# A change to a kernel

A Trainium2 kernel in raw Bass. Each change is traced through the code before it is run; then its result is given, and at the end why.

## The inputs

From the reference program:

~~~python
D_MODEL = 1024
BATCH = 1
SEQ = 512
DEPTH = 1
NORM_EPS = 1e-6
NEG_INF = -1e30
TOP_BONUS = 1e9
NUM_BUCKETS = 32
T5_MAX_DISTANCE = 128
NSA_HEADS = 8
NSA_KV_GROUPS = 2
NSA_HEAD_DIM = 64
CMP_LEN = 32
CMP_STRIDE = 16
SEL_BLOCK = 64
SEL_TOPK = 16
WINDOW = 512
NSA_Q_BLOCK = 128
NSA_WIDTH = NSA_HEADS * NSA_HEAD_DIM
NSA_KV_WIDTH = NSA_KV_GROUPS * NSA_HEAD_DIM
N_NSA_BRANCH = 3
GLA_HEADS = 4
GLA_KEY_DIM = 64
GLA_VAL_DIM = 128
GLA_GATE_RANK = 16
GLA_GATE_TAU = 16.0
GLA_CHUNK = 64
MOBA_HEADS = 8
MOBA_HEAD_DIM = 64
MOBA_BLOCK = 256
MOBA_TOPK = 3
MOBA_Q_BLOCK = 32
MOBA_WIDTH = MOBA_HEADS * MOBA_HEAD_DIM
N_BRANCHES = 3
FFN_HIDDEN = ((8 * D_MODEL + 3 * 256 - 1) // (3 * 256)) * 256
D_IN = sum(SPLIT_SIZES)
kernel_name = 'hybrid_nsa_gla_moba_block'
_drawn_inputs = setup_inputs
def setup_inputs(seed: int = 0) -> dict:
    key = jax.random.key(seed)
    ks = jax.random.split(key, 22)
    L, dk = DEPTH, NSA_HEAD_DIM
    def nrm(k, shape, scale):
        return jax.random.normal(k, shape, jnp.float32) * scale
    return {
        'x': nrm(ks[0], (BATCH, SEQ, D_MODEL), 1.0),
        'rel_bias': nrm(ks[1], (NUM_BUCKETS, NSA_HEADS + MOBA_HEADS), 0.2),
        'norm_mix_pre': 1.0 + nrm(ks[2], (L, D_MODEL), 0.02),
        'norm_mix_post': 1.0 + nrm(ks[3], (L, D_MODEL), 0.02),
        'norm_ffn_pre': 1.0 + nrm(ks[4], (L, D_MODEL), 0.02),
        'norm_ffn_post': 1.0 + nrm(ks[5], (L, D_MODEL), 0.02),
        'w_in': nrm(ks[6], (L, D_MODEL, D_IN), D_MODEL ** -0.5),
        'nsa_pe_k': nrm(ks[7], (L, CMP_LEN, dk), 0.1),
        'nsa_pe_v': nrm(ks[8], (L, CMP_LEN, dk), 0.1),
        'nsa_cmp_k_w1': nrm(ks[9], (L, CMP_LEN * dk, dk), (CMP_LEN * dk) ** -0.5),
        'nsa_cmp_k_w2': nrm(ks[10], (L, dk, dk), dk ** -0.5),
        'nsa_cmp_v_w1': nrm(ks[11], (L, CMP_LEN * dk, dk), (CMP_LEN * dk) ** -0.5),
        'nsa_cmp_v_w2': nrm(ks[12], (L, dk, dk), dk ** -0.5),
        'gla_gate_w2': nrm(ks[13], (L, GLA_GATE_RANK, GLA_HEADS * GLA_KEY_DIM), GLA_GATE_RANK ** -0.5),
        'gla_gate_b': nrm(ks[14], (L, GLA_HEADS * GLA_KEY_DIM), 0.1),
        'gla_norm': 1.0 + nrm(ks[15], (L, GLA_VAL_DIM), 0.02),
        'w_branch_a': nrm(ks[16], (L, NSA_WIDTH, D_MODEL), NSA_WIDTH ** -0.5),
        'w_branch_b': nrm(ks[17], (L, GLA_HEADS * GLA_VAL_DIM, D_MODEL), (GLA_HEADS * GLA_VAL_DIM) ** -0.5),
        'w_branch_c': nrm(ks[18], (L, MOBA_WIDTH, D_MODEL), MOBA_WIDTH ** -0.5),
        'w_out': nrm(ks[19], (L, D_MODEL, D_MODEL), D_MODEL ** -0.5),
        'w_ffn_in': nrm(ks[20], (L, D_MODEL, 2 * FFN_HIDDEN), D_MODEL ** -0.5),
        'w_ffn_out': nrm(ks[21], (L, FFN_HIDDEN, D_MODEL), FFN_HIDDEN ** -0.5),
    }
def setup_inputs(seed=0):
    import zlib
    import numpy as np
    out = dict(_drawn_inputs(seed))
    spreads = {}
    factors = {'norm_mix_post': 3.635,
     'norm_ffn_pre': 3.462,
     'norm_ffn_post': 16.234,
     'nsa_pe_k': 34.768,
     'gla_norm': 3.809,
     'rel_bias': 2.716,
     'nsa_pe_v': 4.48}
    for name, (base, spread) in spreads.items():
        noise = np.random.default_rng([zlib.crc32(name.encode()), seed]).standard_normal(out[name].shape)
        drawn = base * np.exp(spread * noise) if base else spread * noise
        out[name] = jnp.asarray(drawn.astype(out[name].dtype))
    for name, factor in factors.items():
        out[name] = (out[name] * factor).astype(out[name].dtype)
    return out
~~~

## The kernel

This version passes the check below. Parts that the changes do not touch are left out, as marked.

~~~python
from contextlib import ExitStack
import numpy as np
import concourse.bass as bass
from concourse import mybir
F32 = mybir.dt.float32
F32R = mybir.dt.float32r
BF16 = mybir.dt.bfloat16
U16 = mybir.dt.uint16
U8 = mybir.dt.uint8
ALU = mybir.AluOpType
ACT = mybir.ActivationFunctionType
AX = mybir.AxisListType
P = 128
SEQ, D = 512, 1024
NT = SEQ // P
KD = D // P
HID = 2816
NF = HID // P
EPS = 1e-6
MASKED = -1e30
CHUNK = 1024
RAW_SLOTS, SPLIT_SLOTS = 4, 2
A_Q, A_KC, A_VC, A_KS, A_VS, A_KW, A_VW, A_G = 0, 512, 640, 768, 896, 1024, 1152, 1280
B_Q, B_K, B_V, B_R, B_LR = 1304, 1560, 1816, 2328, 2840
# ... lines 25 to 34 left out
C_OUT = C_BR + N_GATES // 2
C_FIN = C_OUT + 8
C_FOUT = C_FIN + 2 * NF
# ... lines 38 to 80 left out
def program(nc, wpack, small_d, rows_d, mask_d, x_d, out_d):
    ctx = ExitStack()
    with ctx:
        def sem(name):
            return ctx.enter_context(nc.semaphore(name))
        bank = [ctx.enter_context(nc.psum_tensor(f"bank{i}", [P, 512], F32)) for i in range(8)]
# ... lines 87 to 91 left out
        wh = at(48, "w_hi", [P, SPLIT_SLOTS, CHUNK], F32R)
        wl = at(56, "w_lo", [P, SPLIT_SLOTS, CHUNK], F32R)
# ... lines 94 to 98 left out
        stat = at(69.5, "stat", [P, 96])
        minus_half = at(69.875, "minus_half", [P, 4])
        gsq = at(70, "gsq", [P, 512])
        headones = stat[:, 80:82]
# ... lines 103 to 118 left out
        xs = at(112, "xs", [P, NT, D])
# ... lines 120 to 156 left out
        xr = at(88, "xr", [P, NT, D])
        wpost = at(104, "wpost", [P, D])
        wfpre = at(108, "wfpre", [P, D])
        x1 = at(128, "x1", [P, NT, D])
        xn = at(144, "xn", [P, 2, D])
        junk = at(152, "junk", [P, 512])
        junk_x = at(154, "junk_x", [P, D])
        wfpost = at(160, "wfpost", [P, D])
        extra = {}
        for name, first, kib in (("out", C_OUT + 4, 72), ("gate0", C_FIN, 168), ("gate1", C_FIN + 2, 184)):
# ... lines 167 to 170 left out
        act = at(72, "act", [P, NF, SEQ])
        ash = at(116, "as_hi", [P, 2, SEQ], F32R)
        asl = at(120, "as_lo", [P, 2, SEQ], F32R)
        silu = at(124, "silu", [P, 2, SEQ])
        small_in, mask_in = sem("small_in"), sem("mask_in")
        x_in = [sem(f"x_in{t}") for t in range(NT)]
        xr_in, posts_in, wfpost_in, stored = sem("xr_in"), sem("posts_in"), sem("wfpost_in"), sem("stored")
# ... lines 178 to 180 left out
        w_used = sem("w_used")
# ... lines 182 to 208 left out
        bias_far, s_full, s_max, s_exp = sem("bias_far"), sem("s_full"), sem("s_max"), sem("s_exp")
        s_rcp, s_prob, t_full, pv_done = sem("s_rcp"), sem("s_prob"), sem("t_full"), sem("pv_done")
        t_hi, t_lo = sem("t_hi"), sem("t_lo")
        head_part, head_sum = sem("head_part"), sem("head_sum")
        head_hi, head_lo = sem("head_hi"), sem("head_lo")
        gl_copied, p_full = sem("gl_copied"), sem("p_full")
# ... lines 215 to 220 stand in the diff
        f_sig, f_free, a_hi, a_lo = sem("f_sig"), sem("f_free"), sem("a_hi"), sem("a_lo")
        z_full, z_sq, z_ms, z_rstd, out_ready = (sem("z_full"), sem("z_sq"), sem("z_ms"), sem("z_rstd"),
                                                 sem("out_ready"))
        block = ctx.enter_context(nc.Block())
        def landed(eng, slot, turn):
            eng.wait_ge(w_in[slot], 16 * (turn + 1))
# ... lines 227 to 231 left out
        def split_weights(c):
            return extra.get(c) or (wh[:, c % SPLIT_SLOTS, :], wl[:, c % SPLIT_SLOTS, :])
        def slot_free(eng, c):
            if c in (C_OUT + 4, C_OUT + 5, C_FIN, C_FIN + 1):
                eng.wait_ge(pv_done, len(UNITS))
            elif c in (C_FIN + 2, C_FIN + 3):
                eng.wait_ge(d_ml, KD)
            elif c in (C_OUT + 6, C_OUT + 7):
                eng.wait_ge(w_used, c - 3)
            elif c in (C_FIN + 4, C_FIN + 5):
                eng.wait_ge(w_used, C_OUT + 8)
            else:
                eng.wait_ge(w_used, c - SPLIT_SLOTS + 1)
        def single_out(eng, c):
            eng.wait_ge(s_free[SINGLE[c] % 2], SINGLE[c] // 2 + 1)
        def tile_done(eng, c, group, t):
            if t < NT - 1:
                eng.wait_ge(tm_done, 3 * group + t + 1)
            else:
                eng.wait_ge(w_used, c + 1)
        def y_part_done(eng, t, half):
            if 2 * t + half < 2 * NT - 1:
                eng.wait_ge(y_full, 2 * t + half + 1)
            else:
                eng.wait_ge(w_used, C_OUT + 8)
# ... lines 257 to 321 left out
        def attention_act(sa, hi):
            sa.wait_ge(near_out, 16)
            for u in range(STEPS):
# ... lines 325 to 349 left out
                if u % 4 == 1 and 0 <= u // 4 - 1 < N_GATES:
                    f = u // 4 - 1
                    sa.wait_ge(w_used, C_GATE + f + 1)
# ... lines 353 to 355 left out
                    hi(C_GATE + f + 2)
        def transposed_lo(ve, t):
            for half in range(2):
                ve.wait_ge(n_hi, 2 * t + half + 1)
                ve.tensor_tensor(hl[:, 4 * half:4 * half + 4, P * t:P * t + P],
                                 bank[4 * half + t][:, :].rearrange("p (k c) -> p k c", k=4),
                                 hh[:, 4 * half:4 * half + 4, P * t:P * t + P].bitcast(F32),
                                 ALU.subtract).then_inc(n_lo, 1)
        def compressed_scores(ve, link):
            aux_out(ve, "cbias")
            by_head = cmpb[:, :, :].rearrange("p q (a r) -> p (q a) r", a=2)
            for t in range(NT):
# ... lines 368 to 370 left out
                link(ve.tensor_tensor(mine, both[:, :, 0, :], by_head[:, :, 24 - 8 * t:56 - 8 * t], ALU.add))
                ve.tensor_tensor(mine, mine, both[:, :, 1, :], ALU.add).then_inc(tm_free[t], 1)
# ... lines 373 to 386 left out
            ve.tensor_tensor(pcs[:, :, :], pcs[:, :, :], cst[:, 3, :].unsqueeze(2).broadcast_to([P, 32, 32]),
                             ALU.mult).then_inc(cs_prob, 1)
        def attention_dve(ve, link, lo):
            ve.wait_ge(ob_out, 32)
            ve.wait_ge(near_out, 16)
            for u in range(STEPS):
                if u < len(UNITS):
# ... lines 394 to 401 left out
                    ve.tensor_tensor_reduce(probs(u), score_bank(u)[:, 0:n], fullb[:, k % 2, 512 - n:512],
                                            -1.0, 3e38, ALU.add, ALU.min, stat_of(u, 0)).then_inc(s_max, 1)
# ... lines 404 to 407 left out
                if u % 4 == 0 and 0 <= H < len(PASSES):
# ... lines 409 to 415 left out
                    else:
                        g = 3 * head_column(n) + (1 if br == "s" else 2)
                        link(ve.reciprocal(mine[:, 3, :], mine[:, 1, :]))
                        ve.tensor_tensor(mine[:, 2, :], mine[:, 3, :], gate[:, :, g], ALU.mult).then_inc(s_rcp, 1)
# ... lines 420 to 428 left out
                if n is not None:
                    part = head_rows(n)[0]
                    ve.wait_ge(head_part, n + 1)
                    ve.tensor_tensor(part, output_bank(n)[0:64, :], part, ALU.add).then_inc(head_sum, 1)
# ... lines 433 to 455 left out
        def attention_pe(te, mm, three):
# ... lines 457 to 462 left out
            for u in range(STEPS):
                if u < len(UNITS):
                    br, n, i = UNITS[u]
                    cols, m = slice(P * i, P * i + P), P * (i + 1)
# ... lines 467 to 471 left out
                    mm(score_bank(u)[:, 0:m], query(n)[:, cols], k2[:, 0:m], start=True, stop=False)
                    mm(score_bank(u)[:, 0:m], query(n)[:, cols], k1[:, 0:m], start=False, stop=True).then_inc(s_full, 1)
# ... lines 474 to 501 left out
                if u < len(UNITS):
# ... lines 503 to 509 left out
                    for k in (2 * r, 2 * r + 1):
                        last = three(gate_bank(f)[:, :], wh[:, c % 2, k * P:k * P + P], wl[:, c % 2, k * P:k * P + P],
                                     hh[:, k, :], hl[:, k, :], k == 0, k == KD - 1)
                    if r == UNITS_PER_GATE - 1:
                        last.then_inc(w_used, 1)
        @block.sync
        def _(sp):
# ... lines 517 to 593 left out
            sp.dma_start(xr[:, :, :], x_d.rearrange("(t p) d -> p t d", p=P)).then_inc(xr_in, 16)
            sp.dma_start(wpost[:, :], rows_d[0, :, :]).then_inc(posts_in, 16)
# ... lines 596 to 604 left out
            for c in range(C_OUT + RAW_SLOTS, C_FIN + 4 + RAW_SLOTS):
                fetch(c)
            first = C_FIN + 4 + RAW_SLOTS
            with sp.Fori(0, (N_CHUNKS - first) // RAW_SLOTS) as i:
                for j in range(RAW_SLOTS):
                    c = first + j
                    sp.wait_ge(w_lo_dve, i * RAW_SLOTS + (c - RAW_SLOTS + 1 - C_MERGE))
                    sp.dma_start(raw[:, c % RAW_SLOTS, :],
                                 wpack[bass.ds(i * RAW_SLOTS + c, 1), :, :].rearrange("o p n -> (o p) n")
                                 ).then_inc(w_in[c % RAW_SLOTS], 16)
            for c in range(first + (N_CHUNKS - first) // RAW_SLOTS * RAW_SLOTS, N_CHUNKS):
# ... lines 616 to 624 stand in the diff
            pool.memset(tri[:, :], 1.0 / 16).then_inc(zeros_ready, 1)
            pool.memset(minus_half[:, :], -0.5).then_inc(zeros_ready, 1)
            pool.memset(flip[:, :], 0.0).then_inc(zeros_ready, 1)
            pool.wait_ge(zeros_ready, 4)
            pool.affine_select(out=ident[:, :], in_=ident[:, :], compare_op=ALU.not_equal, fill=1.0, base=0,
                               pattern=[[-1, P]], channel_multiplier=1).then_inc(const_ready, 1)
# ... lines 631 to 637 left out
            for t in range(NT):
                pool.wait_ge(ms_ready, t + 1)
                pool.tensor_tensor(stat[:, 4 + t:5 + t], stat[:, t:t + 1], minus_half[:, 0:1], ALU.pow).then_inc(rstd_ready, 1)
            def lo(c):
                s, b = c % RAW_SLOTS, c % SPLIT_SLOTS
                n = WIDTH.get(STRAIGHT[c][0], CHUNK)
                landed(pool, s, c // RAW_SLOTS)
                pool.wait_ge(w_hi, c + 1)
                pool.tensor_tensor(wl[:, b, 0:n], raw[:, s, 0:n], wh[:, b, 0:n].bitcast(F32),
                                   ALU.subtract).then_inc(w_lo_pool, 1)
            def scale(u):
                n = P * (UNITS[u][2] + 1)
                pool.wait_ge(s_rcp, u // 4 + 1)
                pool.tensor_tensor(probs(u), probs(u), stat_of(u, 2).broadcast_to([P, n]), ALU.mult).then_inc(s_prob, 1)
# ... lines 652 to 655 left out
            lo(0)
            lo(1)
            for c in range(C_MERGE):
                if c + 2 < C_MERGE:
                    lo(c + 2)
# ... lines 661 to 663 left out
                if 0 <= k < NT:
                    pool.wait_ge(o_ms, k + 1)
                    pool.tensor_tensor(stat[:, 32 + 4 * k:36 + 4 * k], stat[:, 16 + 4 * k:20 + 4 * k],
# ... lines 667 to 675 left out
            def y_power(t):
                pool.wait_ge(y_ms, t + 1)
                pool.tensor_tensor(stat[:, 8 + t:9 + t], stat[:, 4 + t:5 + t], minus_half[:, 0:1],
                                   ALU.pow).then_inc(y_rstd, 1)
            def x_power(t):
                pool.wait_ge(x_ms, t + 1)
                pool.tensor_tensor(stat[:, 24 + t:25 + t], stat[:, 20 + t:21 + t], minus_half[:, 0:1],
# ... lines 683 to 686 left out
            for t in range(NT):
                pool.wait_ge(z_ms, t + 1)
                pool.tensor_tensor(stat[:, 40 + t:41 + t], stat[:, 36 + t:37 + t], minus_half[:, 0:1],
                                   ALU.pow).then_inc(z_rstd, 1)
        @block.scalar
        def _(sa):
            sa.dma_start(lmask[:, :, :], mask_d[:, :, :]).then_inc(mask_in, 16)
            def hi(c):
                s = c % RAW_SLOTS
                n = WIDTH.get(STRAIGHT[c][0], CHUNK) if c < C_MERGE else CHUNK
                landed(sa, s, c // RAW_SLOTS)
                if c >= SPLIT_SLOTS:
                    slot_free(sa, c)
                sa.activation(split_weights(c)[0][:, 0:n], raw[:, s, 0:n], ACT.Copy).then_inc(w_hi, 1)
            for i, t in enumerate((1, 3)):
                sa.wait_ge(x_in[t], 16)
                sa.activation(gr[:, 2 * i:2 * i + 2, :].rearrange("p a b -> p (a b)"), xs[:, t, :], ACT.Square,
                              accum_out=stat[:, 12 + t:13 + t]).then_inc(sq_act, 1)
            hi(0)
            sa.wait_ge(small_in, 16)
            for k in range(KD):
# ... lines 708 to 710 left out
                if k == 1:
                    hi(1)
# ... lines 713 to 715 left out
            for c in range(C_MERGE):
                kind, j = STRAIGHT[c]
                hi(c + 2)
                ps = single_bank(c) if c in SINGLE else None
                done = s_free[SINGLE[c] % 2] if c in SINGLE else None
                if c in SINGLE:
                    sa.wait_ge(w_used, c + 1)
# ... lines 723 to 743 left out
                elif kind == "br" and j == 3:
                    for t in range(NT):
                        tile_done(sa, c, 1, t)
                        sa.activation(gr[:, t, :], bank[t][:, :], ACT.Silu).then_inc(tm_free[t], 1)
# ... lines 748 to 809 left out
            attention_act(sa, hi)
            for s in range(N_GATES):
# ... lines 812 to 816 left out
                if s % 2 == 0 and s > 0:
                    hi(C_BR + s // 2 + 1)
# ... lines 819 to 821 left out
            for m in range(1, 8):
                hi(C_OUT + m)
            hi(C_FIN)
            hi(C_FIN + 1)
            def y_squares(t, half):
                y_part_done(sa, t, half)
                if 2 * t + half > 0:
                    sa.wait_ge(y_sq, 2 * t + half)
                sa.activation(junk[:, :], bank[4 * (1 - half) + t][:, :], ACT.Square,
                              accum_out=stat[:, 48 + 2 * t + half:49 + 2 * t + half]).then_inc(y_sq, 1)
            def x_squares(t):
                if t > 0:
                    sa.wait_ge(x_sq, t)
                sa.wait_ge(x1_ready, t + 1)
                sa.activation(junk_x[:, :], x1[:, t, :], ACT.Square,
                              accum_out=stat[:, 28 + t:29 + t]).then_inc(x_sq, 1)
            y_squares(0, 0)
            hi(C_FIN + 2)
            y_squares(0, 1)
            hi(C_FIN + 3)
            y_squares(1, 0)
            x_squares(0)
            y_squares(1, 1)
            y_squares(2, 0)
            x_squares(1)
            transposed_hi(sa, 0)
            y_squares(2, 1)
            y_squares(3, 0)
# ... lines 850 to 867 stand in the diff
                        if part == 1:
                            sa.wait_ge(w_used, i * 4 + C_FIN + 2 * f + 1)
                            sa.wait_ge(f_free, i * 2 + f + 1)
                            sa.activation(silu[:, f - 2, :], bank[2 * f - 4][:, :], ACT.Silu).then_inc(f_sig, 1)
                        sa.wait_ge(w_in[c % RAW_SLOTS], i * 16 + 16 * (c // RAW_SLOTS + 1))
                        sa.wait_ge(w_used, i * 4 + c - SPLIT_SLOTS + 1)
                        sa.activation(wh[:, c % 2, :], raw[:, c % RAW_SLOTS, :], ACT.Copy).then_inc(w_hi, 1)
            def act_hi(k):
                sa.wait_ge(f_free, k + 3)
# ... lines 877 to 886 stand in the diff
                    sa.wait_ge(w_used, i * 4 + c - 1)
                    sa.activation(ash[:, k % 2, :], act[:, bass.ds(i * 4 + k, 1), :].rearrange("p o n -> p (o n)"),
                                  ACT.Copy).then_inc(a_hi, 1)
                    sa.wait_ge(w_in[c % RAW_SLOTS], i * 16 + 16 * (c // RAW_SLOTS + 1))
                    sa.activation(wh[:, c % 2, :], raw[:, c % RAW_SLOTS, :], ACT.Copy).then_inc(w_hi, 1)
            for k in range(20, NF):
# ... lines 893 to 904 stand in the diff
            def link(ins):
                chain[0] += 1
                ins.then_inc(dchain, 1)
                ve.wait_ge(dchain, chain[0])
            def x_sum(t):
                ve.wait_ge(x_in[t], 16)
                link(ve.tensor_tensor_reduce(gv[:, t:t + 2, :].rearrange("p a b -> p (a b)"), xs[:, t, :],
                                             xs[:, t, :], 1.0, 0.0, ALU.mult, ALU.add, stat[:, 12 + t:13 + t]))
            def x_average(t):
                if t % 2:
                    ve.wait_ge(sq_act, t // 2 + 1)
                ve.tensor_scalar(stat[:, t:t + 1], stat[:, 12 + t:13 + t], 1.0 / D, EPS, ALU.mult,
                                 ALU.add).then_inc(ms_ready, 1)
            def x_scale(t):
                ve.wait_ge(rstd_ready, t + 1)
                ve.tensor_scalar(xs[:, t, :], xs[:, t, :], stat[:, 4 + t:5 + t], None, ALU.mult).then_inc(xn_ready, 1)
# ... lines 921 to 931 left out
            for k in range(KD):
                ve.wait_ge(h_hi, k + 1)
                ve.scalar_tensor_tensor(out=hl[:, k, :], in0=input_bank(k)[:, :], scalar=small[:, S_PRE + k:S_PRE + k + 1],
                                        in1=hh[:, k, :].bitcast(F32), op0=ALU.mult,
                                        op1=ALU.subtract).then_inc(h_lo, 1)
            def lo(c):
                high, low = split_weights(c)
                ve.wait_ge(w_hi, c + 1)
                ve.tensor_tensor(low, raw[:, c % RAW_SLOTS, :], high.bitcast(F32), ALU.subtract).then_inc(w_lo_dve, 1)
# ... lines 941 to 969 left out
            def gla_mul(l):
# ... lines 971 to 978 left out
                ve.tensor_tensor(z[:, :, 0, :], z[:, :, 0, :], level_view(gk[:, :], s)[:, :, 0, :],
                                 ALU.mult).then_inc(z_ready, 1)
                for odd in range(2):
                    rows = slice(64 * odd, 64 * odd + 64)
                    later = "p (g n u s) -> p g n u s"
                    ve.tensor_tensor(qblock[rows, l % 2, :, odd, :].rearrange("p g (n s) -> p g n s", s=s),
                                     zz[rows, l % 2, :].rearrange(later, g=8, u=2, s=s)[:, :, :, 1, :],
                                     gq[rows, :].rearrange(later, g=8, u=2, s=s)[:, :, :, 1, :],
                                     ALU.mult).then_inc(z_ready, 1)
# ... lines 988 to 1009 left out
            for c in range(C_MERGE):
# ... lines 1011 to 1013 left out
                if kind == "agl":
                    aux_full(ve, "gates")
                    g2 = gate[:, :, :].rearrange("p t g -> p (t g)")
                    ve.tensor_scalar(g2, aux_bank("gates")[:, 0:96], 1.0, None, ALU.add).then_inc(aux_free[0], 1)
                    aux_out(ve, "gates")
                    ve.reciprocal(g2, g2).then_inc(gate_ready, 1)
                elif kind in ("kc", "vc"):
                    kv = 0 if kind == "kc" else 1
                    ve.wait_ge(w_used, c + 1)
# ... lines 1023 to 1026 left out
                    for odd, g in KX_PARTS:
                        dst, src = kx_part(kxl, ps, kv, odd, g)
                        ins = ve.tensor_tensor(dst, src, kx_part(kxh, ps, kv, odd, g)[0].bitcast(F32), ALU.subtract)
                    ins.then_inc(done, 1)
                elif kind in ("w1k", "w1v"):
                    kv = 0 if kind == "w1k" else 1
                    ve.wait_ge(w_used, c + 1)
                    link(ve.tensor_copy(ghid[:, 4, kv:kv + 1], ps[0:64, 64:65]))
                    ve.tensor_scalar(ghid[:, 0, 64 * kv:64 * kv + 64], ps[0:64, 0:64], ghid[:, 4, kv:kv + 1], None,
                                     ALU.add).then_inc(done, 1)
                elif kind in ("ks", "kw", "aq", "cq", "ck"):
                    order = [x for x in STRAIGHT if x[0] in ("ks", "kw", "aq", "cq", "ck")]
                    first, second, factor = stacked(kind, j)
                    for half, (hi_, lo_, of) in enumerate((first, second)):
                        ve.wait_ge(s_hi, 8 + 2 * order.index((kind, j)) + half + 1)
                        ins = ve.scalar_tensor_tensor(out=lo_, in0=of(ps), scalar=factor, in1=hi_.bitcast(F32),
                                                      op0=ALU.mult, op1=ALU.subtract)
                    ins.then_inc(done, 1)
# ... lines 1045 to 1054 left out
                if c == 2:
                    for k in range(2):
                        aux_full(ve, f"z{k}")
                        ve.tensor_tensor(gz[:, 512 * k:512 * k + 512].rearrange("p (t n) -> p t n", t=2),
                                         aux_bank(f"z{k}")[:, :].rearrange("p (t n) -> p t n", t=2),
                                         small[:, S_GB:S_GB + 256].unsqueeze(1).broadcast_to([P, 2, 256]),
                                         ALU.add).then_inc(aux_free[AUX_AT[f"z{k}"] % 2], 1)
# ... lines 1062 to 1071 left out
                if c == 12:
                    ve.tensor_tensor(gz[:, :], gq[:, :], gk[:, :], ALU.mult).then_inc(qk_ready, 1)
                    gla_pick(6)
                    for odd in range(2):
                        link(ve.memset(headones[:, odd:odd + 1], 0.0))
                        ve.memset(headones[64 * odd:64 * odd + 64, odd:odd + 1], 1.0).then_inc(qk_ready, 1)
                    link(ve.memset(state[:, :, :], 0.0))
                if c == 13:
# ... lines 1080 to 1084 left out
                    ve.tensor_tensor(zz[:, 0, :], zz[:, 0, :], gk[:, :], ALU.mult).then_inc(kd_ready, 1)
                    ve.tensor_tensor(zz[:, 1, :], zz[:, 1, :], gq[:, :], ALU.mult).then_inc(kd_ready, 1)
                if 15 <= c < 19:
                    t = c - 15
                    if t < 3:
                        aux_full(ve, f"s{t}")
                        ps_s = aux_bank(f"s{t}")[:, :].rearrange("p (a n) -> p a n", a=2)
                        own = [(slice(64 * odd, 64 * odd + 64), p, slice(P * odd, P * odd + P))
# ... lines 1093 to 1095 left out
                        for rows, p, cols in own:
                            if t == 0:
                                ins = ve.tensor_copy(state[rows, p, cols], ps_s[rows, p, cols])
                            else:
                                ins = ve.scalar_tensor_tensor(out=state[rows, p, cols], in0=state[rows, p, cols],
                                                              scalar=ebl[rows, 4 * p + t:4 * p + t + 1],
                                                              in1=ps_s[rows, p, cols], op0=ALU.mult, op1=ALU.add)
                            if (rows.start, p) == (64, 1):
                                ins.then_inc(aux_free[AUX_AT[f"s{t}"] % 2], 1)
                            else:
                                link(ins)
                    ve.wait_ge(o_sq, t + 1)
                    link(ve.tensor_reduce(stat[:, 64 + 4 * t:68 + 4 * t],
                                          gsq[:, :].rearrange("p (h c) -> p h c", h=4), AX.X, ALU.add))
                    ve.tensor_scalar(stat[:, 16 + 4 * t:20 + 4 * t], stat[:, 64 + 4 * t:68 + 4 * t], 1.0 / 128, EPS,
                                     ALU.mult, ALU.add).then_inc(o_ms, 1)
# ... lines 1112 to 1114 left out
                    for h in range(4):
                        ins = ve.scalar_tensor_tensor(out=gr[:, t, P * h:P * h + P], in0=ps_o[:, P * h:P * h + P],
                                                      scalar=stat[:, 32 + 4 * t + h:33 + 4 * t + h],
                                                      in1=gr[:, t, P * h:P * h + P], op0=ALU.mult, op1=ALU.mult)
                    ins.then_inc(aux_free[AUX_AT[f"o{t}"] % 2], 1)
                if c == 19:
                    for t in range(NT):
                        ve.wait_ge(ot_hi, t + 1)
                        ve.scalar_tensor_tensor(out=obl[:, :, P * t:P * t + P],
                                                in0=bank[t][:, :].rearrange("p (h c) -> p h c", h=4),
                                                scalar=small[:, S_GNORM:S_GNORM + 1],
                                                in1=obh[:, :, P * t:P * t + P].bitcast(F32), op0=ALU.mult,
# ... lines 1127 to 1129 left out
                    link(ve.tensor_tensor(ghid[:, 1, :], ghid[:, 0, :], ghid[:, 0, :], ALU.mult))
                    link(ve.tensor_scalar(ghid[:, 1, :], ghid[:, 1, :], GELU_3, GELU_1, ALU.mult, ALU.add))
                    link(ve.tensor_tensor(ghid[:, 2, :], ghid[:, 1, :], ghid[:, 0, :], ALU.mult))
                    ve.tensor_scalar(ghid[:, 2, :], ghid[:, 2, :], -80.0, None, ALU.max).then_inc(hid_u, 1)
                    ve.wait_ge(hid_e, 1)
                    link(ve.tensor_scalar(ghid[:, 3, :], ghid[:, 3, :], 1.0, None, ALU.add))
                    link(ve.reciprocal(ghid[:, 3, :], ghid[:, 3, :]))
                    ve.tensor_tensor(ghid[:, 5, :], ghid[:, 3, :], ghid[:, 0, :], ALU.mult).then_inc(hid_ready, 1)
                if c == 20:
                    aux_full(ve, "cmp")
                    ps_c = aux_bank("cmp")
                    link(ve.tensor_copy(ckc[0:64, 0, :], ps_c[0:64, 0:64]))
# ... lines 1142 to 1149 left out
                if c == FIRST_MOBA:
                    compressed_scores(ve, link)
                if c + 2 >= C_MERGE:
                    lo(c + 2)
# ... lines 1154 to 1156 left out
            attention_dve(ve, link, lo)
            for s in range(N_GATES):
                n, b = divmod(s, 3)
                m = mrg[:, n % 2, :]
                if s % 2 == 0 and s > 0:
                    lo(C_BR + s // 2 + 1)
# ... lines 1163 to 1165 left out
                else:
                    ve.wait_ge(w_used, C_BR + s // 2 + 1)
# ... lines 1168 to 1171 left out
                ve.tensor_tensor(m if b == 0 else prod[:, :], sig[:, s % 2, :], bank[s % 4][:, :],
                                 ALU.mult).then_inc(d_free, 1)
                if b > 0:
                    ve.wait_ge(d_free, s + 3)
                    ve.tensor_tensor(m, m, prod[:, :], ALU.add).then_inc(d_acc, 1)
# ... lines 1177 to 1179 left out
            for m in range(1, 10):
                lo(C_OUT + m)
            def y_mean(t):
                ve.wait_ge(y_sq, 2 * t + 2)
                link(ve.tensor_tensor(stat[:, t:t + 1], stat[:, 48 + 2 * t:49 + 2 * t],
                                      stat[:, 49 + 2 * t:50 + 2 * t], ALU.add))
                ve.tensor_scalar(stat[:, 4 + t:5 + t], stat[:, t:t + 1], 1.0 / D, EPS, ALU.mult,
# ... lines 1187 to 1201 stand in the diff
                                 ALU.add).then_inc(x_ms, 1)
            def normalised(t):
                ve.wait_ge(x_rstd, t + 1)
# ... lines 1205 to 1227 stand in the diff
            ve.engine_nop().then_inc(f_free, 2)
            for f in range(2):
# ... lines 1230 to 1236 stand in the diff
                        ve.wait_ge(w_hi, i * 4 + c + 1)
                        ve.tensor_tensor(wl[:, c % 2, :], raw[:, c % RAW_SLOTS, :], wh[:, c % 2, :].bitcast(F32),
                                         ALU.subtract).then_inc(w_lo_dve, 1)
                        if part == 0:
                            ve.wait_ge(f_sig, i * 2 + f + 1)
                            ve.wait_ge(w_used, i * 4 + C_FIN + 2 * f + 2)
                            ve.tensor_tensor(act[:, bass.ds(i * 2 + f, 1), :].rearrange("p o n -> p (o n)"),
                                             silu[:, f - 2, :], bank[2 * f - 3][:, :], ALU.mult).then_inc(f_free, 1)
            def act_lo(k):
# ... lines 1246 to 1255 stand in the diff
                    ve.wait_ge(a_hi, i * 4 + k + 1)
                    ve.tensor_tensor(asl[:, k % 2, :], act[:, bass.ds(i * 4 + k, 1), :].rearrange("p o n -> p (o n)"),
                                     ash[:, k % 2, :].bitcast(F32), ALU.subtract).then_inc(a_lo, 1)
                    ve.wait_ge(w_hi, i * 4 + c + 1)
                    ve.tensor_tensor(wl[:, c % 2, :], raw[:, c % RAW_SLOTS, :], wh[:, c % 2, :].bitcast(F32),
                                     ALU.subtract).then_inc(w_lo_dve, 1)
            for k in range(20, NF):
                act_lo(k)
                lo(C_FOUT + k)
            def z_mean(t):
                ve.wait_ge(z_sq, 2 * t + 2)
                link(ve.tensor_tensor(stat[:, t:t + 1], stat[:, 56 + 2 * t:57 + 2 * t],
# ... lines 1268 to 1285 stand in the diff
            def three(out, lh, ll, rh, rl, start, stop):
                mm(out, ll, rh, start=start, stop=False, skip_group_check=True)
                mm(out, lh, rl, start=False, stop=False, skip_group_check=True)
                return mm(out, lh, rh, start=False, stop=stop, skip_group_check=True)
            def feature_major(out, b, nk=KD, xh=hh, xl=hl, at_=0):
                for k in range(nk):
                    cols = slice(at_ + k * P, at_ + k * P + P)
                    last = three(out, wh[:, b, cols], wl[:, b, cols], xh[:, k, :], xl[:, k, :],
# ... lines 1294 to 1296 left out
            for t in range(NT):
                te.wait_ge(xn_ready, t + 1)
                for k in range(KD):
                    ins = te.transpose(input_bank(k)[:, t * P:t * P + P], xs[:, t, k * P:k * P + P], ident[:, :])
                    if t == NT - 1:
                        ins.then_inc(xT_full, 1)
# ... lines 1303 to 1327 left out
            def token_major(c):
# ... lines 1329 to 1331 left out
                for t in range(NT):
# ... lines 1333 to 1335 left out
                    for k in range(nk):
                        cols = slice(k * width, k * width + width)
                        last = three(bank[t][:, 0:width], hh[:, nk * j + k, t * P:t * P + P],
                                     hl[:, nk * j + k, t * P:t * P + P], wh[:, b, cols], wl[:, b, cols],
# ... lines 1340 to 1343 left out
            def chunk(c):
# ... lines 1345 to 1352 left out
                if kind == "agl":
                    for k in range(KD):
                        te.wait_ge(h_lo, k + 1)
                        last = three(single_bank(c)[0:64, :], wh[:, b, 64 * k:64 * k + 64],
                                     wl[:, b, 64 * k:64 * k + 64], hh[:, k, :], hl[:, k, :], k == 0, k == KD - 1)
                elif kind in ("bv", "br", "nv", "cv"):
                    last = token_major(c)
                elif kind in ("w1k", "w1v"):
                    kv = 0 if kind == "w1k" else 1
                    single_out(te, slot_of("kc" if kv == 0 else "vc"))
                    for k in range(16):
                        cols = slice(k // 8, k // 8 + 66)
                        last = three(single_bank(c)[0:64, 0:66], wh[:, b, 64 * k:64 * k + 64],
                                     wl[:, b, 64 * k:64 * k + 64], kxh[:, kv, k % 8, cols], kxl[:, kv, k % 8, cols],
# ... lines 1367 to 1369 left out
                last.then_inc(w_used, 1)
# ... lines 1371 to 1462 left out
            attention_pe(te, mm, three)
            branch = [(oa[:, :, 0, :], oa[:, :, 1, :]), (ob2[:, 0, :, :], ob2[:, 1, :, :]),
                      (oc[:, :, 0, :], oc[:, :, 1, :])]
            for s in range(N_GATES):
# ... lines 1467 to 1478 left out
                feature_major(bank[s % 4][:, :], c % 2, nk=4, xh=xh, xl=xl,
                              at_=512 * part).then_inc(p_full if part == 0 else w_used, 1)
            def out_part(m, t):
                q, half = OUT_ORDER[m]
                high, low = split_weights(C_OUT + m)
                for k in range(2):
                    kk = 2 * q + k
                    cols = slice(512 * k, 512 * k + 512)
                    last = three(bank[4 * (1 - half) + t][:, :], meh[:, kk, t * P:t * P + P],
                                 mel[:, kk, t * P:t * P + P], high[:, cols], low[:, cols],
                                 q == 0 and k == 0, q == 3 and k == 1)
                return last
            def normalised_transposes(t):
                te.wait_ge(n_ready, t + 1)
                for half in range(2):
                    for k in range(4):
                        last = te.transpose(bank[4 * half + t][:, k * P:k * P + P],
                                            xn[:, t % 2, (4 * half + k) * P:(4 * half + k) * P + P], ident[:, :])
                    last.then_inc(n_T, 1)
            def up_half(c, out, tokens):
# ... lines 1499 to 1501 left out
                for k in range(KD):
                    cols = slice(k * P, k * P + P)
                    last = three(out[:, tokens], high[:, cols], low[:, cols], hh[:, k, tokens], hl[:, k, tokens],
                                 k == 0, k == KD - 1)
                return last
            for m in range(4):
# ... lines 1508 to 1514 left out
                last.then_inc(w_used, 1)
            te.wait_ge(d_ml, KD)
            for t in range(NT):
                for half, parts in enumerate(((6, 4), (5, 7))):
# ... lines 1519 to 1525 left out
                    else:
                        last.then_inc(w_used, 4)
# ... lines 1528 to 1530 left out
            early, late = slice(0, 256), slice(256, 512)
            up_half(C_FIN, bank[0], early)
            up_half(C_FIN + 1, bank[1], early)
            normalised_transposes(2)
            up_half(C_FIN + 2, bank[4], early)
            normalised_transposes(3)
            up_half(C_FIN + 3, bank[5], early)
            te.wait_ge(n_lo, 8)
            for k, b in enumerate((0, 1, 4, 5)):
                up_half(C_FIN + k, bank[b], late).then_inc(w_used, 1)
            with te.Fori(0, NF // 2 - 1) as i:
                for f in range(2, 4):
                    te.wait_ge(f_free, i * 2 + f + 1)
                    for part in range(2):
                        c = C_FIN + 2 * f + part
# ... lines 1546 to 1567 stand in the diff
                    te.wait_ge(w_hi, i * 4 + C_FOUT + k + 1)
                    te.wait_ge(w_lo_dve, i * 4 + C_FOUT + k + 1 - C_MERGE)
                    te.wait_ge(a_hi, i * 4 + k + 1)
                    te.wait_ge(a_lo, i * 4 + k + 1)
                    for t in range(NT):
                        last = down(k, t, False, False)
                    last.then_inc(w_used, 1)
            for k in range(18, 20):
                te.wait_ge(w_hi, C_FOUT + k + 1)
                lo_split(te, C_FOUT + k)
                te.wait_ge(a_hi, k + 1)
                te.wait_ge(a_lo, k + 1)
                for t in range(NT):
                    last = down(k, t, False, False)
                last.then_inc(w_used, 1)
            te.wait_ge(w_hi, N_CHUNKS)
            lo_split(te, N_CHUNKS - 1)
# ... lines 1585 to 1592 stand in the diff
    return np.ascontiguousarray(np.stack(masks, 1).astype(np.uint16))
def pack_weights(a):
    w, out = a["w_in"][0], []
    packed = np.zeros((N_CHUNKS, P, CHUNK), np.float32)
    def tiles(m):
        k, n = m.shape
        return m.reshape(k // P, P, n).transpose(1, 0, 2).reshape(P, k // P * n)
    cols = {"bq": (B_Q, P), "bk": (B_K, P), "kc": (A_KC, P), "vc": (A_VC, P), "ks": (A_KS, P), "kw": (A_KW, P),
            "cq": (C_Q, P), "ck": (C_K, P), }
    for kind, j in STRAIGHT:
        if kind == "agl":
            gap = np.zeros((D, 16), np.float32)
            out.append(tiles(np.concatenate([w[:, B_LR:B_LR + 16], gap, w[:, A_G:A_G + 24], gap[:, :8]], 1)))
        elif kind in cols:
            at, n = cols[kind]
# ... lines 1608 to 1619 left out
    for n in range(KD):
        for b in range(3):
            out.append(tiles(w[:, M_G + D * b + P * n:M_G + D * b + P * n + P]))
# ... lines 1623 to 1631 left out
    for q, half in OUT_ORDER:
        out.append(tiles(a["w_out"][0][256 * q:256 * q + 256, 512 * half:512 * half + 512]))
    for f in range(NF):
        for side in range(2):
            out.append(tiles(a["w_ffn_in"][0][:, HID * side + P * f:HID * side + P * f + P]))
    for k in range(NF):
# ... lines 1638 to 1656 left out
def kernel(**inputs):
# ... lines 1658 to 1660 left out
    rows = np.stack([np.broadcast_to(a[n][0], (P, D)) for n in
# ... lines 1662 to 1668 left out
    args.append(nc.dram_tensor("x_out", (1, SEQ, D), F32, kind="ExternalOutput").ap())
    program(nc, *args)
    return run_bass_kernel_spmd(nc, [arrays], core_ids=[0]).results[0]["x_out"]
~~~

## The check

Each version is built for the chip and then run in the instruction-level simulator with its race detector on. The run must end, and the outputs must be finite and agree with the reference within bounds. A version can fail by a data race, a semaphore race, a deadlock, NaN or inf, wrong values, a read of memory that it has not written, or a refusal by the build. The simulator fills memory that was never written with NaN and refuses most reads of bytes that still belong to an earlier tile.

## Change 1, to the kernel above

~~~diff
--- before.py
+++ after.py
@@ -215,6 +215,7 @@
         gl_stored = [sem("gl_stored0"), sem("gl_stored1")]
         gl_read = [sem(f"gl_read{i}") for i in range(4)]
         d_sig, d_free, d_acc, d_mh, d_ml = sem("d_sig"), sem("d_free"), sem("d_acc"), sem("d_mh"), sem("d_ml")
+        y_weighted, z_weighted = sem("y_weighted"), sem("z_weighted")
         y_full, y_sq, y_ms, y_rstd, x1_ready = sem("y_full"), sem("y_sq"), sem("y_ms"), sem("y_rstd"), sem("x1_ready")
         x_sq, x_ms, x_rstd, n_ready, n_T = sem("x_sq"), sem("x_ms"), sem("x_rstd"), sem("n_ready"), sem("n_T")
         n_hi, n_lo = sem("n_hi"), sem("n_lo")
@@ -616,9 +617,10 @@
                 fetch(c)
             sp.dma_start(wfpost[:, :], rows_d[2, :, :]).then_inc(wfpost_in, 16)
             for t in range(NT):
+                cols = slice(0, D) if t < NT - 1 else slice(0, 512)
                 sp.wait_ge(out_ready, t + 1)
-                sp.dma_start(out_d[0, t * P:(t + 1) * P, :], x1[:, t, :]).then_inc(stored, 16)
-            sp.wait_ge(stored, 16 * NT)
+                sp.dma_start(out_d[0, t * P:(t + 1) * P, cols], x1[:, t, cols]).then_inc(stored, 16)
+            sp.wait_ge(stored, 16 * (NT + 1))
         @block.gpsimd
         def _(pool):
             pool.memset(ident[:, :], 0.0).then_inc(zeros_ready, 1)
@@ -850,18 +852,18 @@
             transposed_hi(sa, 1)
             x_squares(2)
             y_squares(3, 1)
+            x_squares(3)
             hi(C_FIN + 4)
-            x_squares(3)
-            hi(C_FIN + 5)
             transposed_hi(sa, 2)
             transposed_hi(sa, 3)
+            hi(C_FIN + 5)
             def silu_of(f):
                 sa.wait_ge(w_used, C_FIN + 2 * f + 1)
                 sa.wait_ge(f_free, f + 1)
                 sa.activation(silu[:, f, :], bank[4 * f][:, :], ACT.Silu).then_inc(f_sig, 1)
             silu_of(0)
             silu_of(1)
-            with sa.Fori(0, NF // 2 - 1) as i:
+            with sa.Fori(0, NF // 2 - 2) as i:
                 for f in range(2, 4):
                     for part in range(2):
                         c = C_FIN + 2 * f + 2 + part
@@ -877,10 +879,16 @@
                 if k >= 2:
                     sa.wait_ge(w_used, C_FOUT + k - 1)
                 sa.activation(ash[:, k % 2, :], act[:, k, :], ACT.Copy).then_inc(a_hi, 1)
-            for k in range(4):
+            for f in range(NF - 2, NF):
+                hi(C_FIN + 2 * f + 2)
+                act_hi(f - NF + 2)
+                sa.wait_ge(w_used, C_FIN + 2 * f + 1)
+                sa.wait_ge(f_free, f + 1)
+                sa.activation(silu[:, f % 2, :], bank[2 * (f % 2)][:, :], ACT.Silu).then_inc(f_sig, 1)
+                hi(C_FIN + 2 * f + 3)
+            for k in range(2, 4):
                 act_hi(k)
-                if k >= 2:
-                    hi(C_FOUT + k)
+                hi(C_FOUT + k)
             with sa.Fori(0, 4) as i:
                 for k in range(4, 8):
                     c = C_FOUT + k
@@ -893,12 +901,14 @@
                 act_hi(k)
                 hi(C_FOUT + k)
             for t in range(NT):
-                sa.wait_ge(z_full, t + 1)
                 for half in range(2):
+                    sa.wait_ge(z_full, 2 * t + half + 1)
                     if t + half > 0:
                         sa.wait_ge(z_sq, 2 * t + half)
                     sa.activation(junk[:, :], bank[4 * half + t][:, :], ACT.Square,
                                   accum_out=stat[:, 56 + 2 * t + half:57 + 2 * t + half]).then_inc(z_sq, 1)
+            sa.wait_ge(out_ready, NT + 1)
+            sa.dma_start(out_d[0, (NT - 1) * P:NT * P, 512:1024], x1[:, NT - 1, 512:1024]).then_inc(stored, 16)
         @block.vector
         def _(ve):
             chain = [0]
@@ -1187,15 +1197,15 @@
                                  ALU.add).then_inc(y_ms, 1)
             ve.wait_ge(xr_in, 16)
             ve.wait_ge(posts_in, 32)
+            def weighted(t, half):
+                y_part_done(ve, t, half)
+                cols = slice(512 * half, 512 * half + 512)
+                ve.tensor_tensor(x1[:, t, cols], bank[4 * (1 - half) + t][:, :], wpost[:, cols], ALU.mult).then_inc(y_weighted, 1)
             def residual(t):
                 ve.wait_ge(y_rstd, t + 1)
-                for half in range(2):
-                    ins = ve.scalar_tensor_tensor(out=x1[:, t, 512 * half:512 * half + 512],
-                                                  in0=bank[4 * (1 - half) + t][:, :], scalar=stat[:, 8 + t:9 + t],
-                                                  in1=wpost[:, 512 * half:512 * half + 512], op0=ALU.mult,
-                                                  op1=ALU.mult)
-                link(ins)
-                ve.tensor_tensor(x1[:, t, :], x1[:, t, :], xr[:, t, :], ALU.add).then_inc(x1_ready, 1)
+                ve.wait_ge(y_weighted, 2 * t + 2)
+                ve.scalar_tensor_tensor(out=x1[:, t, :], in0=x1[:, t, :], scalar=stat[:, 8 + t:9 + t],
+                                        in1=xr[:, t, :], op0=ALU.mult, op1=ALU.add).then_inc(x1_ready, 1)
             def x_mean(t):
                 ve.wait_ge(x_sq, t + 1)
                 ve.tensor_scalar(stat[:, 20 + t:21 + t], stat[:, 28 + t:29 + t], 1.0 / D, EPS, ALU.mult,
@@ -1205,23 +1215,20 @@
                 ve.wait_ge(x1_ready, t + 1)
                 ve.scalar_tensor_tensor(out=xn[:, t % 2, :], in0=x1[:, t, :], scalar=stat[:, 24 + t:25 + t],
                                         in1=wfpre[:, :], op0=ALU.mult, op1=ALU.mult).then_inc(n_ready, 1)
-            for t in range(2):
+            weighted(0, 0)
+            for t in range(NT):
+                weighted(t, 1)
                 y_mean(t)
                 residual(t)
-                lo(C_FIN + 2 + t)
+                if t < 2:
+                    lo(C_FIN + 2 + t)
+                else:
+                    transposed_lo(ve, t - 2)
                 x_mean(t)
+                if t + 1 < NT:
+                    weighted(t + 1, 0)
                 normalised(t)
-            transposed_lo(ve, 0)
-            y_mean(2)
-            residual(2)
-            transposed_lo(ve, 1)
-            x_mean(2)
-            normalised(2)
-            y_mean(3)
-            residual(3)
             lo(C_FIN + 4)
-            x_mean(3)
-            normalised(3)
             transposed_lo(ve, 2)
             transposed_lo(ve, 3)
             lo(C_FIN + 5)
@@ -1230,7 +1237,7 @@
                 ve.wait_ge(f_sig, f + 1)
                 ve.wait_ge(w_used, C_FIN + 2 * f + 2)
                 ve.tensor_tensor(act[:, f, :], silu[:, f, :], bank[4 * f + 1][:, :], ALU.mult).then_inc(f_free, 1)
-            with ve.Fori(0, NF // 2 - 1) as i:
+            with ve.Fori(0, NF // 2 - 2) as i:
                 for f in range(2, 4):
                     for part in range(2):
                         c = C_FIN + 2 * f + 2 + part
@@ -1246,10 +1253,16 @@
                 ve.wait_ge(a_hi, k + 1)
                 ve.tensor_tensor(asl[:, k % 2, :], act[:, k, :], ash[:, k % 2, :].bitcast(F32),
                                  ALU.subtract).then_inc(a_lo, 1)
-            for k in range(4):
+            for f in range(NF - 2, NF):
+                lo(C_FIN + 2 * f + 2)
+                act_lo(f - NF + 2)
+                ve.wait_ge(f_sig, f + 1)
+                ve.wait_ge(w_used, C_FIN + 2 * f + 2)
+                ve.tensor_tensor(act[:, f, :], silu[:, f % 2, :], bank[2 * (f % 2) + 1][:, :], ALU.mult).then_inc(f_free, 1)
+                lo(C_FIN + 2 * f + 3)
+            for k in range(2, 4):
                 act_lo(k)
-                if k >= 2:
-                    lo(C_FOUT + k)
+                lo(C_FOUT + k)
             with ve.Fori(0, 4) as i:
                 for k in range(4, 8):
                     c = C_FOUT + k
@@ -1268,18 +1281,28 @@
                                       stat[:, 57 + 2 * t:58 + 2 * t], ALU.add))
                 ve.tensor_scalar(stat[:, 36 + t:37 + t], stat[:, t:t + 1], 1.0 / D, EPS, ALU.mult,
                                  ALU.add).then_inc(z_ms, 1)
+            def z_weight(t, half):
+                ve.wait_ge(z_full, 2 * t + half + 1)
+                cols = slice(512 * half, 512 * half + 512)
+                ve.tensor_tensor(xn[:, t % 2, cols], bank[4 * half + t][:, :], wfpost[:, cols], ALU.mult).then_inc(z_weighted, 1)
+            def z_out(t, cols):
+                ve.wait_ge(z_rstd, t + 1)
+                ve.wait_ge(z_weighted, 2 * t + 2)
+                ve.scalar_tensor_tensor(out=x1[:, t, cols], in0=xn[:, t % 2, cols], scalar=stat[:, 40 + t:41 + t],
+                                        in1=x1[:, t, cols], op0=ALU.mult, op1=ALU.add).then_inc(out_ready, 1)
             ve.wait_ge(wfpost_in, 16)
-            z_mean(0)
+            z_weight(0, 0)
             for t in range(NT):
-                ve.wait_ge(z_rstd, t + 1)
-                for half in range(2):
-                    link(ve.scalar_tensor_tensor(out=xn[:, t % 2, 512 * half:512 * half + 512],
-                                                 in0=bank[4 * half + t][:, :], scalar=stat[:, 40 + t:41 + t],
-                                                 in1=wfpost[:, 512 * half:512 * half + 512], op0=ALU.mult,
-                                                 op1=ALU.mult))
-                if t + 1 < NT:
-                    z_mean(t + 1)
-                ve.tensor_tensor(x1[:, t, :], x1[:, t, :], xn[:, t % 2, :], ALU.add).then_inc(out_ready, 1)
+                z_weight(t, 1)
+                z_mean(t)
+                if t < NT - 1:
+                    if t >= 1:
+                        ve.wait_ge(out_ready, t)
+                    z_weight(t + 1, 0)
+                    z_out(t, slice(0, D))
+                else:
+                    z_out(t, slice(0, 512))
+                    z_out(t, slice(512, D))
         @block.tensor
         def _(te):
             mm = nc.tensor.matmul
@@ -1546,22 +1569,28 @@
                         te.wait_ge(w_hi, i * 4 + c + 1)
                         te.wait_ge(w_lo_dve, i * 4 + c + 1 - C_MERGE)
                         feature_major(bank[2 * f + part - 4][:, :], c % 2).then_inc(w_used, 1)
+            def down_half(k, t, half, start, stop):
+                b, bw = k % 2, (C_FOUT + k) % 2
+                cols = slice(512 * half, 512 * half + 512)
+                return three(bank[4 * half + t][:, :], ash[:, b, t * P:t * P + P], asl[:, b, t * P:t * P + P],
+                             wh[:, bw, cols], wl[:, bw, cols], start, stop)
             def down(k, t, start, stop):
-                b, bw = k % 2, (C_FOUT + k) % 2
-                for half in range(2):
-                    cols = slice(512 * half, 512 * half + 512)
-                    last = three(bank[4 * half + t][:, :], ash[:, b, t * P:t * P + P], asl[:, b, t * P:t * P + P],
-                                 wh[:, bw, cols], wl[:, bw, cols], start, stop)
-                return last
+                down_half(k, t, 0, start, stop)
+                return down_half(k, t, 1, start, stop)
             for k in range(2):
                 te.wait_ge(w_hi, C_FOUT + k + 1)
                 lo_split(te, C_FOUT + k)
                 te.wait_ge(a_hi, k + 1)
                 te.wait_ge(a_lo, k + 1)
                 if k == 0:
+                    for t in range(NT):
+                        down_half(k, t, 1, True, False)
                     te.wait_ge(f_free, NF + 2)
-                for t in range(NT):
-                    last = down(k, t, k == 0, False)
+                    for t in range(NT):
+                        last = down_half(k, t, 0, True, False)
+                else:
+                    for t in range(NT):
+                        last = down(k, t, False, False)
                 last.then_inc(w_used, 1)
             with te.Fori(0, 4) as i:
                 for k in range(2, 6):
@@ -1585,8 +1614,9 @@
             te.wait_ge(a_hi, NF)
             te.wait_ge(a_lo, NF)
             for t in range(NT):
-                down(NF - 2, t, False, False)
-                down(NF - 1, t, False, True).then_inc(z_full, 1)
+                for half in range(2):
+                    down_half(NF - 2, t, half, False, False)
+                    down_half(NF - 1, t, half, False, True).then_inc(z_full, 1)
 def level_masks():
     j, i = np.arange(P)[:, None], np.arange(P)[None, :]
     masks = [(i // (2 * s) == j // (2 * s)) & (j // s % 2 == 0) & (i // s % 2 == 1) for s in LEVELS] + [i == j]
~~~

### Trace

1. Hunks in order.
 - Semaphores `y_weighted` and `z_weighted` are added.
 - Sync: the store of tile 3 covers columns 0:512, and the final wait becomes `16 * (NT + 1)`.
 - Scalar: `x_squares(3)` and `hi(C_FIN + 5)` move. The gate loop loses a trip, and f=20,21 are unrolled with `act_hi(0)`, `act_hi(1)` inside. `z_full` is waited per half, and a last half-tile DMA is added.
 - Vector: `weighted` writes `x1` from PSUM before the rstd, and `residual` becomes one in-place instruction. The tile order is a loop. The FFN tail is unrolled. `z_weight` and `z_out` replace the old epilogue.
 - Tensor: `down` is split by halves, chunk 0 starts on banks 4..7, and `z_full` counts 8.

2. FFN trips. Scalar and Vector now run `Fori(0, 9)`: f=2,3 at i=0, f=10,11 at i=4, f=18,19 at i=8. f=20,21 follow unrolled. Tensor still runs 10 trips, the last with f=20,21 on `bank[2 * f + part - 4]` for local f=2,3, that is banks 0,1 and 2,3. The unrolled code reads `bank[2 * (f % 2)]` and `bank[2 * (f % 2) + 1]`: 0,1 for 20 and 2,3 for 21. The silu slot is `f % 2`, as `f - 2` gave. Banks and slots agree.

3. Do the tail counts agree? NF=22, so C_FOUT=C_FIN+44.
 - f=20: `hi` splits C_FIN+42, then silu waits `w_used` C_FIN+41 and `f_free` 21. The initial 2 plus acts 0..18 make 21, so silu slot 0 has been consumed. `hi` of C_FIN+43 follows.
 - f=21: C_FOUT, then silu at `w_used` C_FIN+43 and `f_free` 22, then C_FOUT+1.
 - Generic `slot_free` waits `c - 1`, the same value the loop writes as `i * 4 + c - SPLIT_SLOTS + 1`. Vector waits `f_sig` 21 and 22, and silus 0..20 give 21.
 The w_hi order stays monotone in c, and no increment is missing.

4. Are the early activation splits safe? `act_hi(0)` waits `f_free` 3, which means act 0 has been written. It writes `ash` at 116..120 KiB, and `act_lo(0)` writes `asl` at 120..124. `act` ends at 72+44=116, silu occupies 124..128, and x1 starts at 128. The visible overlapping tensor is `xs`, 112..128, consumed at the first transposes. Other tensors at those addresses may stand in left-out lines. For k=2, `act_hi` waits `w_used` C_FOUT+1, so slot 0 is rewritten only after its matmuls.

5. Could the tail form a cycle? Tensor's last gate chunk, C_FIN+43, needs only its hi and lo, issued in f=20 after silu(20) and act 20, which need C_FIN+40 and +41. At f=21 `hi(C_FOUT)` needs `w_used` C_FOUT-1, that is C_FIN+42 finished. Vector runs `lo(C_FOUT)`, then `act_lo(1)` on `a_hi` 2, and Scalar issues `act_hi(1)` before silu(21). Act 21 needs `w_used` C_FOUT. Tensor k=0 needs C_FOUT split and `a_hi`, `a_lo` 1, runs banks 4..7, then waits `f_free` 24. Vector reaches 24 without anything from k=0. `lo(C_FOUT+1)` follows for k=1. There is no cycle.

6. Are banks 4..7 free when `down_half(k, t, 1, True, False)` starts? Banks 4,5 held f=1, read before `f_free` 4, and Tensor has waited 22. Banks 6,7 held transposes 2,3, closed by `te.wait_ge(n_lo, 8)`. Banks 0..3 are gated by `f_free` 24. Each bank gets one start, at k=0. Later k accumulate, and the PSUM page's rule on `first_mm` holds because one group occupies each bank.

7. Middle section, Vector against Scalar.
 - t=0: `weighted` (0,0) and (0,1), `y_mean` on y_sq 2, `residual`, `lo(C_FIN+2)`, `x_mean` on x_sq 1, `weighted(1,0)`, `normalised(0)`. Scalar already puts `y_squares(1, 0)` before `x_squares(0)`, so requiring that part early adds no new dependence.
 - t=1: `weighted(2,0)` precedes `normalised(1)`, and Scalar's y20 precedes x1.
 - t=2: `transposed_lo(0)` needs n_hi 2, and Scalar's first transposed copy comes before y21. `weighted(3,0)` precedes `normalised(2)`, and y30 precedes x2.
 - t=3: `transposed_lo(1)` needs n_hi 4, given before x2. `x_mean(3)` needs `x_squares(3)`, now right after y31 and dependent only on `residual(3)`.
 Tensor's order in lines 1519..1530 is left out. Vector's mean order y0 x0 y1 x1 y2 x2 y3 x3 matches the old one, so Pool's powers see the same sequence.

8. Buffers of that section. `xn` slot 0 is rewritten by `normalised(2)` after `transposed_lo(0)`, and slot 1 by `normalised(3)` after `transposed_lo(1)`. `residual` waits `y_weighted` 2t+2, exactly the writes issued so far, closing the same-engine read-after-write the VectorE page warns about. `wpost` and `xr` waits stand before. Transposes overwrite bank t and 4+t only after `n_ready`, downstream of that wait.

9. New concurrent PSUM reads. `weighted(t, half)` and `y_squares(t, half)` both become ready at `y_part_done` and both read `bank[4 * (1 - half) + t]` on all partitions. Formerly Vector waited for `y_rstd`, after the squares. The same holds for `z_weight` and the z squares at `z_full`. For (0, 0), for each second half and for the z pairs nothing orders the two reads. The Trainium skill's PSUM page says ScalarE read against VectorE read in one bank and quadrant raises `PSUM_COLLISION` on silicon. Neither access writes, so the stored values give no data hazard; whether the detector reports a pair of reads is not settled by the printed code. This risk remains open.

10. Epilogue. Tensor increments `z_full` in order (t, half), 1..8, with both readers waiting 2t+half+1. `z_weight(2,0)` reuses xn slot 0 after `out_ready` 1, and `z_weight(3,0)` slot 1 after `out_ready` 2. `z_out(t)` waits `z_weighted` 2t+2, covering both of its halves; the third possible increment follows them on Vector's FIFO. `z_out` is in place at equal addresses. The inputs of `z_weight` are one PSUM tensor and one SBUF tensor, fp32, legal.

11. Stores. `out_ready` reaches 3 after tile 2, 4 after the first half of tile 3, and 5 after the second. Sync waits 4 and stores 0:512; Scalar waits 5 and stores 512:1024, disjoint in DRAM. `stored` totals 5*16=80, and Sync waits 80 only once, so increments from two queues cannot satisfy it early.

12. Arithmetic: y·w·r + x equals the former y·r·w + x up to rounding. Counts, slots and cycles all close. The riskiest new access is Vector's read of a bank in `weighted` beside Scalar's Square; against Tensor's write it is closed by `y_part_done`, and against later transposes by `n_ready`, while the pair of reads stays unordered. A pass is forecast, with a bank-conflict report as the main alternative.

Verdict before the run: it passes the check (chance of passing: 72 in 100).

### Result

The version failed with a data race.

~~~text
PsumBankConflict: PSUM bank conflict (core 0): DVE READ(bank4) and the earlier Activation READ(bank4) both use PSUM bank 4, partitions 0-31, and nothing orders them: the earlier instruction is Activation instruction #465 and engine DVE is only synchronized with Activation instructions through #464.
Prior Instruction I-2225 : ACT Activation wait:S[y_full]>=1 out=[dt.float32@junk_121_set:[[512, 128], [1, 512]], dt.float32@stat_59_set+48:[[96, 128], [1, 1]]] in=[dt.float32@bank4_set:[[512, 128], [1, 512]], 0, 1, 0] func=ActivationFunctionType.Square  update:S[y_sq]++1
Current Instruction I-3756 : DVE TensorTensor wait:S[y_full]>=1 out=[dt.float32@x1_119_set:[[4096, 128], [1, 512]]] in=[dt.float32@bank4_set:[[512, 128], [1, 512]], dt.float32@wpost_117_set:[[1024, 128], [1, 512]]] op=AluOpType.mult  update:S[y_weighted]++1
~~~

## Trying a fix

Step 9 found it: both reads of `bank4`, `y_squares(0, 0)` and `weighted(0, 0)`, wait only for `y_full` 1. Activation #465 must be ordered first, so `weighted` needs the matching `y_sq` count, and `z_weight` the matching `z_sq` count for the same slip.

~~~diff
--- before.py
+++ after.py
@@ -1200,4 +1200,5 @@
             def weighted(t, half):
                 y_part_done(ve, t, half)
+                ve.wait_ge(y_sq, 2 * t + half + 1)
                 cols = slice(512 * half, 512 * half + 512)
                 ve.tensor_tensor(x1[:, t, cols], bank[4 * (1 - half) + t][:, :], wpost[:, cols], ALU.mult).then_inc(y_weighted, 1)
@@ -1284,4 +1285,5 @@
             def z_weight(t, half):
                 ve.wait_ge(z_full, 2 * t + half + 1)
+                ve.wait_ge(z_sq, 2 * t + half + 1)
                 cols = slice(512 * half, 512 * half + 512)
                 ve.tensor_tensor(xn[:, t % 2, cols], bank[4 * half + t][:, :], wfpost[:, cols], ALU.mult).then_inc(z_weighted, 1)
~~~

Each square completes before Vector reads its bank, in both sections. `weighted(t + 1, 0)` needs `y_sq` 2t+3, which Scalar reaches before `x_squares(t)`; `weighted(t, 1)` needs what `y_mean(t)` awaits next. The z squares wait for nothing on Vector after `z_full`. No cycle arises. The remaining risk is a second fault hidden so far, in left-out Tensor lines, the unrolled tail or the split store. Chance of passing: 88 in 100.

The patched version passed the check.

The run confirms that `y_sq` and `z_sq` order the paired reads; it does not test either hunk alone, and the patched version was not run on a chip. This cures the fault. It gives up the overlap of a multiply with the Square of its own bank, while the first half's multiply may still run beside the second half's Square. The kept `y_part_done` and `z_full` waits are implied by the new ones.

## Why change 1 failed

The rule that decides the case is in the Trainium skill's page on PSUM: two engines that access one bank and quadrant at the same time collide, reads against reads included. Before the change, `residual` read the banks only after `y_rstd`, downstream of both squares through `y_mean` and Pool's power; `z_rstd` did the same in the epilogue.

A chip is harmed when the reads overlap: error 1004, and colliding readers mostly get wrong data. No chip run is shown.

The trace in hindsight. Step 9 found the exact pair and cited the right rule, then failed to draw the verdict. It said "the stored values give no data hazard; whether the detector reports a pair of reads is not settled by the printed code". The PSUM page says that colliding readers mostly get wrong data, so a read pair does endanger values. The check's list of failures names a data race, and the result counts this bank conflict as one.

Step 12 repeated that the pair "stays unordered" and still forecast a pass.

Step 6 holds: "Tensor has waited 22" is a value that covers acts 0 to 19, and so covers `f_free` 4. Step 9's second place, `z_weight` against the z squares, is unordered in the failing version by the code, though no message reports it; the patched version orders it with `z_sq`.

To carry over. When a PSUM read is moved earlier onto the semaphore that already releases another engine's read of the same bank, look for semaphores that order the two readers, directly or through other engines; without them, two engines' reads of one bank and quadrant are a conflict.
